# A change to a kernel

A Trainium2 kernel in raw Bass. Each change is traced through the code before it is run; then its result is given, and at the end why.

## The inputs

From the reference program:

~~~python
D_MODEL = 1024
BATCH = 1
SEQ = 256
DEPTH = 2
GRID_W = 64
CTX_LEN = 256
HEAD_DIM = 64
ROPE_THETA = 10000.0
EPS = 1e-6
NEG_INF = -1e30
Q_BLOCK = 128
POOL_GROUPS = 4
POOL_GROUP_DIM = 64
POOL_DIM = POOL_GROUPS * POOL_GROUP_DIM
POOL_WINDOWS = (2, 4, 8, 16)
B_Q_HEADS = 12
B_KV_HEADS = 4
D_IN_EVEN = POOL_DIM + (B_Q_HEADS + 2 * B_KV_HEADS) * HEAD_DIM
D_MIX_EVEN = POOL_DIM + B_Q_HEADS * HEAD_DIM
C_Q_HEADS = 16
C_KV_HEADS = 4
WINDOW = 128
D_IN_ODD = (C_Q_HEADS + 2 * C_KV_HEADS) * HEAD_DIM
D_MIX_ODD = C_Q_HEADS * HEAD_DIM
PEER_HEADS = 8
PEER_NKEYS = 128
PEER_N_EXPERTS = PEER_NKEYS * PEER_NKEYS
PEER_DKEY = 256
PEER_TOPK = 16
PEER_CHUNK = 128
N_EVEN = (DEPTH + 1) // 2
N_ODD = DEPTH // 2
kernel_name = "hybrid_pool_gqa_swa_peer_dit"
_drawn_inputs = setup_inputs
def setup_inputs(seed: int = 0) -> dict:
    key = jax.random.key(seed)
    ks = jax.random.split(key, 24)
    D = D_MODEL
    nrm = jax.random.normal
    f32 = jnp.float32
    return {
        "x": nrm(ks[0], (BATCH, SEQ, D), f32),
        "c": nrm(ks[1], (BATCH, D), f32),
        "ctx": nrm(ks[2], (BATCH, CTX_LEN, D), f32),
        "c_ctx": nrm(ks[3], (D,), f32),
        "ada_w": nrm(ks[4], (DEPTH, D, 6 * D), f32) * (0.5 * D ** -0.5),
        "ada_b": nrm(ks[5], (DEPTH, 6 * D), f32) * 0.02,
        "norm1_g": 1.0 + 0.05 * nrm(ks[6], (DEPTH, D), f32),
        "norm2_g": 1.0 + 0.05 * nrm(ks[7], (DEPTH, D), f32),
        "final_g": 1.0 + 0.05 * nrm(ks[8], (D,), f32),
        "e_w_in": nrm(ks[9], (N_EVEN, D, D_IN_EVEN), f32) * D ** -0.5,
        "e_q_norm_g": 1.0 + 0.05 * nrm(ks[10], (N_EVEN, HEAD_DIM), f32),
        "e_k_norm_g": 1.0 + 0.05 * nrm(ks[11], (N_EVEN, HEAD_DIM), f32),
        "e_pool_w": nrm(ks[12], (N_EVEN, POOL_GROUPS, POOL_GROUP_DIM, POOL_GROUP_DIM), f32) * POOL_GROUP_DIM ** -0.5,
        "e_pool_scale": 1.0 + 0.1 * nrm(ks[13], (N_EVEN, POOL_DIM), f32),
        "e_w_out": nrm(ks[14], (N_EVEN, D_MIX_EVEN, D), f32) * D_MIX_EVEN ** -0.5,
        "o_w_in": nrm(ks[15], (N_ODD, D, D_IN_ODD), f32) * D ** -0.5,
        "o_sink": nrm(ks[16], (N_ODD, C_Q_HEADS), f32) * 0.5,
        "o_w_out": nrm(ks[17], (N_ODD, D_MIX_ODD, D), f32) * D_MIX_ODD ** -0.5,
        "p_w_q": nrm(ks[18], (DEPTH, D, PEER_HEADS * PEER_DKEY), f32) * D ** -0.5,
        "p_keys1": nrm(ks[19], (DEPTH, PEER_NKEYS, PEER_DKEY // 2), f32) * (PEER_DKEY // 2) ** -0.5,
        "p_keys2": nrm(ks[20], (DEPTH, PEER_NKEYS, PEER_DKEY // 2), f32) * (PEER_DKEY // 2) ** -0.5,
        "p_u": nrm(ks[21], (DEPTH, PEER_N_EXPERTS, D), f32) * D ** -0.5,
        "p_v": nrm(ks[22], (DEPTH, PEER_N_EXPERTS, D), f32),
    }
def setup_inputs(seed=0):
    import zlib
    import numpy as np
    out = dict(_drawn_inputs(seed))
    spreads = {}
    factors = {'e_q_norm_g': 3.848, 'e_k_norm_g': 4.708, 'o_sink': 32.169}
    for name, (base, spread) in spreads.items():
        noise = np.random.default_rng([zlib.crc32(name.encode()), seed]).standard_normal(out[name].shape)
        drawn = base * np.exp(spread * noise) if base else spread * noise
        out[name] = jnp.asarray(drawn.astype(out[name].dtype))
    for name, factor in factors.items():
        out[name] = (out[name] * factor).astype(out[name].dtype)
    return out
~~~

## The kernel

This version passes the check below. Parts that the changes do not touch are left out, as marked.

~~~python
from contextlib import ExitStack
import concourse.bass as bass
from concourse import mybir
F32 = mybir.dt.float32
U32 = mybir.dt.uint32
I32 = mybir.dt.int32
ALU = mybir.AluOpType
ACT = mybir.ActivationFunctionType
AX = mybir.AxisListType
P = 128
# ... lines 11 to 17 stand in the diff
QOFF = (256, 0)
KOFF, VOFF, DIN = 1024, 1280, 1536
CW = 512
# ... lines 21 to 34 left out
SCALE = HD ** -0.5
LOWEST = -3.0e38
MASKED = -1e30 / SCALE
SH1, SC1, G1, SH2, SC2, G2 = range(6)
HALVES = 12
PAIR01 = 9
ORDER = ((2, 3, 0, 1), (0, 1))
ALONE = (False, True)
HEAD_FIRST = False
def units(l):
    return [(tt, h) for tt in range(2) for h in range(0, QH[l], 2)]
def att_close(l, st, lo, n, between):
    s = [("attA", l, st, lo), ("attA", l, st, lo + 1), ("attM", l, st, lo), ("attM", l, st, lo + 1), ("attR", l, st, lo)]
    for i in range(lo, n):
        s += [("attA", l, st, i + 2)] if i + 2 < n else []
        s += [("attB", l, st, i)]
        s += [("attC", l, st, i - 1)] if i > lo else []
        s += [("attM", l, st, i + 2)] if i + 2 < n else []
        s += [("attR", l, st, i + 1)] if i + 1 < n else []
        s += [("attV", l, st, i - 1)] if i > lo else []
        s += between.get(i, [])
    return s + [("attC", l, st, n - 1), ("attV", l, st, n - 1)]
def att_wide(f, l, st, start, lo, hi):
    for i in range(lo, hi):
        n = start + i - lo
        f.setdefault(n + 3, []).append(("attV", l, st, i))
        f.setdefault(n + 2, []).extend([("attR", l, st, i), ("attB", l, st, i), ("attC", l, st, i)])
        f.setdefault(n + 1, []).append(("attM", l, st, i))
        f.setdefault(n, []).append(("attA", l, st, i))
# ... lines 64 to 89 left out
def first_choice(l, tiles, then=()):
# ... lines 91 to 127 left out
def fills0():
# ... lines 129 to 206 left out
    put(f, 102, ("hT", 1, 1, (0,)))
    for n, c in zip((103, 105, 107), (2, 0, 1)):
        put(f, n, ("in", 1, c, (0,)))
# ... lines 210 to 224 stand in the diff
    return s + first_choice(1, first)
def fills1():
    first, second = (0,), (1,)
# ... lines 228 to 260 left out
    return f
SCHEDULE = front0() + gather_stages(0, fills0()) + front1() + gather_stages(1, fills1()) + [("normA", 1, 3, 1), ("normB", 1, 3, 1)]
AT = {s: i for i, s in enumerate(SCHEDULE)}
# ... lines 264 to 270 stand in the diff
    w = []
    for i, s in enumerate(SCHEDULE):
        k, n = s[0], []
        if k == "prep":
            n = [(("rows",), "act", i, 1), (("keys",), "act", i, 1)]
        elif k in ("ada", "in", "poolA", "poolB"):
            n = [(s, "act", i, len(s[3]) if k == "in" else 1)]
        elif k == "adaT":
            n = [(s, "dve", AT[("adaD",) + s[1:]], 1)]
        elif k == "hT":
            n = [(s + (jj,), "act", i, 1) for jj in range(2 * len(s[3]))]
        elif k == "tqk":
            n = [(s + (j,), "act", i, 1) for j in range(2 if s[3] == "q" else 1)]
# ... lines 284 to 292 stand in the diff
            n = [(s, "dve", AT[("outD",) + s[1:]], len(s[2]))]
        elif k == "score":
            n = [(s + (a, h), "act", i, 1) for a in "QR" for h in s[3]]
        elif k == "ixT":
            n = [(s, "dve", AT[("ixD",) + s[1:]], 1)]
# ... lines 298 to 305 left out
    banks, before, user, freed = {}, {}, {}, {b: (-1, b) for b in range(4)}
# ... lines 307 to 311 left out
        before[name] = sorted({user[x] for x in b if x in user}, key=str)
# ... lines 313 to 323 left out
LAST_USE = {first: last for last, first in KEPT.items()}
# ... lines 325 to 334 left out
    sums = [AT["experts", l, ORDER[l][0], 1, 0] for l in range(DEPTH)]
# ... lines 336 to 339 left out
        at, last = AT[name[:-1]], AT[LAST_USE.get(name[:-1], name[:-1])]
# ... lines 341 to 358 left out
class Count:
    def __init__(self, sem, names):
        self.sem, self.pos = sem, {n: i + 1 for i, n in enumerate(names)}
    def at(self, *name):
        return self.pos[name]
def program(nc, t):
# ... lines 365 to 367 left out
    with es:
        def sb(name, shape, dt=F32):
            return es.enter_context(nc.sbuf_tensor(name, shape, dt))
        def sem(name):
            return es.enter_context(nc.semaphore(name))
        X = sb("X", [P, 4, D])
        H = sb("H", [P, 4, D])
        HT = sb("HT", [P, KC, 4 * P])
        BC = sb("BC", [P, 5, D])
        SCR = sb("SCR", [P, 4096])
# ... lines 378 to 381 left out
        BCF = BC[:, 0:3, :].rearrange("p a b -> p (a b)")
        QKVL = BCF.rearrange("p (t n) -> p t n", t=2)
        QNC = BCF[:, 0:1536].rearrange("p (t n) -> p t n", t=2)
        UN = RING[:, 2, 0:512].rearrange("p (t n) -> p t n", t=2)
        KN = [r_.rearrange("p (t n) -> p t n", t=2) for r_ in (RING[:, 2, 512:1024], H[:, 0, 0:512])]
        VC = sb("VC", [P, 2, 256])
        KTS = [[r_.rearrange("p (c n) -> p c n", c=NKV) for r_ in rows]
               for rows in ((BC[:, 3, :], H[:, 1, :]), (H[:, 1, :], BC[:, 4, :]))]
        YT = [[r_.rearrange("p (c n) -> p c n", c=8) for r_ in rows]
              for rows in ((H[:, 0, :], SCR[:, 1024:2048], RING[:, 0, :], H[:, 0, :] if ALONE[0] else RING[:, 1, :]),
                           (H[:, 0, :], SCR[:, 3072:4096] if ALONE[1] else SCR[:, 0:1024]))]
        SC = SCR[:, :].rearrange("p (t s n) -> p t s n", t=2, s=16)
        PR = {(0, CTX): SCR[:, 2048:3072], (0, LAT): SCR[:, 0:1024], (1, LAT): SCR[:, 2048:4096]}
        PT = {(0, CTX): SCR[:, 3072:4096], (0, LAT): H[:, 3, :], (1, LAT): H[:, 2:4, :].rearrange("p a b -> p (a b)")}
# ... lines 396 to 401 stand in the diff
        OH3 = OHR[:, :].rearrange("p (k n) -> p k n", n=NCAND)
        OH = OH3.rearrange("p (h k) n -> p h k n", h=2)
        T2 = OHR[:, 0:1280]
        R1 = H[0:96, 0, 512:640]
        R2 = H[0:48, 0, 640:768]
        CT = sb("CT", [P, 144])
# ... lines 408 to 412 left out
        MOD = sb("MOD", [P, DEPTH, 48, 2])
# ... lines 414 to 416 left out
        PS = sb("PS", [P, 2])
        ident = sb("ident", [P, P])
        MK = sb("MK", [P, 2, P])
# ... lines 420 to 448 left out
        A = sb("A", [P, 2, TOPK])
        GA = sb("GA", [P, 2, TOPK])
        WT = sb("WT", [P, 2, TOPK])
        acc = es.enter_context(nc.psum_tensor("acc", [P, 2, D], F32))
        wk = es.enter_context(nc.psum_tensor("wk", [P, 4, 512], F32))
# ... lines 454 to 458 left out
        act_evac, dve_evac = sem("act_evac"), sem("dve_evac")
# ... lines 460 to 462 left out
        sumsq = Count(sem("sumsq"), norms)
        sqrted = Count(sem("sqrted"), norms)
        normed = Count(sem("normed"), [s[1:] for s in named("normB")])
        ropes = named("rope")
        hsumsq = Count(sem("hsumsq"), [s for s in ropes if s[4] == 0])
# ... lines 468 to 476 stand in the diff
        chosen = Count(sem("chosen"), topks)
        scores_used = Count(sem("scores_used"), topks)
        u_in = [sem(f"u_in{i}") for i in range(NU)]
        v_in = [sem(f"v_in{i}") for i in range(NV)]
        dotted, gelud, weighted, vsum, updated = (sem(n) for n in ("dotted", "gelud", "weighted", "vsum", "updated"))
        dch, ach = sem("dch"), sem("ach")
# ... lines 483 to 486 left out
        def evac(name):
            if name in act_count:
                return act_evac, act_count[name]
            if name in dve_count:
                return dve_evac, dve_count[name]
            return expd.sem, expd.at(*name[1:])
        def made(name):
            return product, work[name] + 1
# ... lines 495 to 506 stand in the diff
                return WR[:, slot, :, :]
            if slot in RSLOTS:
                r = 2 * RSLOTS.index(slot)
# ... lines 510 to 512 left out
            r = EARLY_ROWS[slot - WSLOTS]
            return RING[:, r:r + 2, :].rearrange("p a b -> p (a b)").rearrange("p (k n) -> p k n", k=KC // 2)
        def block_used(name):
            name = LAST_USE.get(name[:-1], name[:-1]) + name[-1:]
# ... lines 517 to 522 stand in the diff
            return next(s for s in named("hT") if s[1:3] == (l, which) and tile in s[3])
        def evicted_in(l, col, tile):
            return evac(next(s for s in named("in") if s[1:3] == (l, col // CW) and tile in s[3]))
        block = es.enter_context(nc.Block())
        @block.sync
        def _(sp):
# ... lines 529 to 534 left out
            for dst, src in rows:
                sp.dma_start(dst, src).then_inc(loaded["rows"], 16)
# ... lines 537 to 541 left out
            for i, name in enumerate(BLOCKS):
                slot, _, before = SLOTS[i]
                if i == 2:
                    sp.dma_start(X[:, 2:4, :], ctx_d[0].rearrange("(a p) d -> p a d", p=P)).then_inc(loaded["ctx"], 16)
# ... lines 546 to 637 left out
        def _(dve):
            last = [None, 0]
            def op(ins, s=None, value=None):
                if s is None:
                    last[1] += 1
                    ins.then_inc(dch, 1)
                    last[0] = (dch, last[1])
                else:
                    ins.then_inc(s, 1)
                    last[0] = (s, value)
            def after():
                dve.wait_ge(*last[0])
            def taken(ins, name):
                op(ins, *evac(name))
            def ready(name):
                dve.wait_ge(*made(name))
# ... lines 654 to 665 left out
            def dots(c, q):
                for s in range(4 * q, 4 * q + 4):
                    dve.wait_ge(u_in[s % NU], 16 * (2 * c + s // NU + 1))
                    nc.vector.scalar_tensor_tensor(out=U[:, s % NU, :], in0=U[:, s % NU, :], scalar=1.0,
                                                   in1=acc[:, 1, :], op0=ALU.mult, op1=ALU.mult,
                                                   accum_out=A[:, c % 2, s:s + 1]).then_inc(dotted, 1)
                last[0] = (dotted, c * TOPK + 4 * q + 4)
            def update(l, tile):
# ... lines 674 to 676 left out
                if n == 0:
                    dve.wait_ge(*evac(("bc", 0, CTX, G2, 1)))
                elif (l, tile) in ((0, 0), (1, 0)):
                    dve.wait_ge(*evac(("bc", l, LAT, G2, 1)))
                nc.vector.tensor_tensor(acc[:, 0, :], acc[:, 0, :], g2, ALU.mult).then_inc(updated, 1)
                dve.wait_ge(updated, 2 * n + 1)
                nc.vector.tensor_tensor(X[:, tile, :], X[:, tile, :], acc[:, 0, :], ALU.add).then_inc(updated, 1)
                last[0] = (updated, 2 * n + 2)
            def expand(out, rows, nh):
                return nc.vector.tensor_tensor(out.rearrange("p h (j k) -> p h j k", j=8),
                                               rows.unsqueeze(2).to_broadcast([P, nh, 8, TOPK]),
                                               M8[:, :].unsqueeze(1).unsqueeze(3).to_broadcast([P, nh, 8, TOPK]), ALU.mult)
            n0, n1 = ((2,) if ALONE[0] else (2, 3)), ((0,) if ALONE[1] else (0, 1))
            norm_after = {(0, 2, 2): ("hT", 0, 1, (2, 3), 3), (0, 2, 3): ("hT", 0, 1, (0, 1) if ALONE[0] else (2, 3), 3),
                          (0, 1, 0): ("hT", 0, 2, n0, 2 * len(n0) - 1), (0, 1, 1): ("hT", 0, 2, n0, 2 * len(n0) - 1),
# ... lines 692 to 698 stand in the diff
                if kind == "prep":
                    op(nc.vector.memset(EPT[:, :], EPS))
                    op(nc.vector.memset(SIL[:, :, :], 0.0))
# ... lines 702 to 708 left out
                    op(nc.vector.tensor_reduce(out=M8[:, :], in_=ident[:, :].rearrange("p (b j) -> p j b", j=8),
                                               axis=AX.X, op=ALU.add))
                    op(nc.vector.tensor_reduce(out=S16[:, :].rearrange("p (r g) -> p r g", r=4),
                                               in_=ident[:, :].rearrange("p (g r j) -> p r g j", g=4, r=4), axis=AX.X, op=ALU.add))
                    op(nc.vector.tensor_reduce(out=SEL[:, :], in_=ident[:, :].rearrange("p (g s) -> p s g", g=4)[:, 0:2, :],
                                               axis=AX.X, op=ALU.add))
# ... lines 715 to 733 left out
                elif kind == "adaD":
# ... lines 735 to 738 left out
                    bias = CT[:, 48 + 48 * l + 4 * k:48 + 48 * l + 4 * k + 4].unsqueeze(2).to_broadcast([P, 4, 2])
                    add = nc.vector.tensor_tensor(cols, bank(name)[:, 0:8].rearrange("p (k s) -> p k s", s=2), bias, ALU.add)
# ... lines 741 to 772 left out
                elif kind == "rope":
# ... lines 774 to 796 left out
                    if st == CTX:
                        dve.wait_ge(loaded["small"], 112)
                        (lo, hi, q), = groups
                        op(nc.vector.tensor_tensor(R, R, GN[:, q, :].unsqueeze(1).to_broadcast([P, nh, HD]), ALU.mult),
                           roped.sem, roped.at(l, tile, which))
# ... lines 802 to 811 left out
                    else:
# ... lines 813 to 818 left out
                        op(nc.vector.tensor_tensor(R, R, a2, ALU.add), roped.sem, roped.at(l, tile, which))
                elif kind == "attM":
# ... lines 821 to 826 left out
                    op(nc.vector.tensor_reduce(out=m[:, 0, :], in_=att_scores(name), axis=AX.X, op=ALU.max))
                    after()
                    if l == 0:
                        op(nc.vector.tensor_scalar(m[:, 1, :], m[:, 0, :], -SCALE, None, ALU.mult),
# ... lines 831 to 846 stand in the diff
                    op(nc.vector.reciprocal(m[:, 2, :], m[:, 2, :]))
                    after()
                    p = probs(PR, l, st, i)
                    for hh in range(2):
# ... lines 851 to 853 left out
                    op(ins, scaled.sem, scaled.at(l, st, i))
                elif kind == "attV":
                    _, l, st, i = s
# ... lines 857 to 863 stand in the diff
                    dve.wait_ge(*evac(("bc", l, tiles[0] // 2, G1, 1)))
                    ready(name)
                    cols = slice(b * CW, (b + 1) * CW)
                    for a in range(len(tiles)):
# ... lines 868 to 874 left out
                elif kind == "topk":
                    _, l, tile, heads, part = s
                    name = s[:4]
                    tt, nh = tile % 2, len(heads)
# ... lines 879 to 883 left out
                    if part == 0:
                        dve.wait_ge(*evac(score_of(l, tile, heads[-1])))
                        topk16([(TV[:, side, h % 2, :], TI[:, side, h % 2, :], SC[:, tt, 2 * h + side, :])
                                for h in heads for side in range(2)])
                        op(nc.vector.tensor_scalar(TF[:, 0, hs, :], TI[:, 0, hs, :], float(NKEYS), float(l * NEXP), ALU.mult, ALU.add),
                           scores_used.sem, scores_used.at(*name))
# ... lines 890 to 950 left out
        def _(act):
            def taken(ins, name):
                ins.then_inc(act_evac, 1)
            def ready(name):
                act.wait_ge(*made(name))
            for s in SCHEDULE:
# ... lines 957 to 972 left out
                elif kind == "hT":
# ... lines 974 to 977 left out
                    for jj in range(2 * len(tiles)):
# ... lines 979 to 981 left out
                        for c in range(each):
                            j = each * jj + c
                            ins = nc.scalar.activation(HT[:, j, tiles[0] * P:tiles[0] * P + n], bank(name)[:, c * n:c * n + n], ACT.Identity,
                                                       bias=MOD[:, l, shift * 8 + j, st:st + 1],
                                                       scale=MOD[:, l, scale * 8 + j, st:st + 1])
                        taken(ins, name)
                elif kind == "in":
                    _, l, c, tiles = s
# ... lines 990 to 995 left out
                    for a, tile in enumerate(tiles):
                        tt = tile % 2
# ... lines 998 to 1008 left out
                elif kind == "poolB":
# ... lines 1010 to 1012 left out
                    for tt in range(2):
                        ins = nc.scalar.activation(YT[0][2 * st + tt][o:o + 64, g // 2, :], bank(s)[o:o + 64, tt * P:tt * P + P], ACT.Copy,
                                                   scale=PS[o:o + 64, g // 2:g // 2 + 1])
                    taken(ins, s)
                elif kind == "rope" and s[4] == 0:
                    act.wait_ge(hsumsq.sem, hsumsq.at(*s))
                    nh = {"qk": 16, "q": 12, "k": 4}[s[3]]
                    nc.scalar.activation(HS[:, 0:nh], HS[:, 0:nh], ACT.Sqrt, bias=EPT[:, :], scale=1.0 / HD).then_inc(hsqrt.sem, 1)
                elif kind == "tqk":
                    _, l, tile, which = s
                    cols = slice(tile * P, tile * P + P)
                    if (l, tile // 2) == (1, CTX):
                        act.wait_ge(updated, 4)
                    for j in range(2 if which == "q" else 1):
                        ready(s + (j,))
                        n = min(4, QH[l] // 2 - 4 * j) if which == "q" else NKV
                        dst = HT[:, 4 * j:4 * j + n, cols] if which == "q" else KTS[l][tile // 2][:, :, (tile % 2) * P:(tile % 2) * P + P]
                        taken(nc.scalar.activation(dst, bank(s + (j,))[:, 0:n * P].rearrange("p (c n) -> p c n", c=n), ACT.Copy), s + (j,))
                elif kind == "attM":
# ... lines 1032 to 1056 stand in the diff
                    if (l, v) == (1, G2):
                        act.wait_ge(updated, 8)
                    if (l, st, v) == (0, LAT, G1):
                        act.wait_ge(*evac(("out", 0, (3,) if ALONE[0] else (2, 3), D // CW - 1)))
                    if (l, v) == (1, G1):
                        act.wait_ge(*evac(("out", 0, (0, 1), D // CW - 1)))
# ... lines 1063 to 1065 left out
                elif kind == "score":
                    _, l, tiles, heads = s
# ... lines 1068 to 1073 left out
                    for h in heads:
                        ready(s + ("R", h))
                        if was:
                            act.wait_ge(scores_used.sem, max(scores_used.at(*choice(was[0], x, h)) for x in was[1:]))
                        taken(nc.scalar.activation(SC[:, t0:t0 + n, 2 * h:2 * h + 2, :],
                                                   bank(s + ("R", h))[:, 0:2 * n * P].rearrange("p (a s n) -> p a s n", a=n, s=2), ACT.Copy), s + ("R", h))
                elif kind == "topk" and s[4] == 2:
                    act.wait_ge(shifted.sem, shifted.at(*s[:4]))
                    sv = SV[:, s[3][0] % 2:s[3][-1] % 2 + 1, :]
                    nc.scalar.activation(sv, sv, ACT.Exp).then_inc(texp.sem, 1)
# ... lines 1084 to 1091 left out
        def _(pe):
            n_work = [0]
            def begin(name):
                i = work[name]
                assert i == n_work[0], (name, WORK[n_work[0]])
                n_work[0] += 1
                for b in BEFORE[name]:
                    pe.wait_ge(*evac(b))
                return bank(name) if BANKS[name] else None
            def done(ins):
                ins.then_inc(product, 1)
# ... lines 1103 to 1106 left out
            def tr(out, in_, k=P):
                return nc.tensor.transpose(out, in_, ident[0:k, 0:k])
# ... lines 1109 to 1124 left out
            for s in SCHEDULE:
# ... lines 1126 to 1158 left out
                elif kind == "hT":
                    _, l, which, tiles = s
# ... lines 1161 to 1170 left out
                elif kind == "in":
                    _, l, c, tiles = s
                    pe.wait_ge(*evac(turned_in(l, 1, tiles[-1]) + (2 * len(turned_in(l, 1, tiles[-1])[3]) - 1,)))
# ... lines 1174 to 1183 left out
                elif kind == "tqk":
                    _, l, tile, which = s
                    st, tt = tile // 2, tile % 2
                    if (l, st) == (1, CTX):
                        pe.wait_ge(*evicted_in(l, KOFF, tile))
                    else:
                        pe.wait_ge(roped.sem, roped.at(l, tile, "qk" if (l, tile, "qk") in roped.pos else which))
                    for j in range(2 if which == "q" else 1):
                        o = begin(s + (j,))
                        for i in range(4 * j, min(4 * j + 4, QH[l] // 2)) if which == "q" else range(NKV):
# ... lines 1194 to 1197 left out
                            else:
                                src = QKVL[:, tt, KOFF + i * HD:KOFF + (i + 1) * HD] if st == LAT else KN[l][:, tt, i * HD:(i + 1) * HD]
                                for q0 in (0, 64):
                                    ins = nc.tensor.matmul(o[q0:q0 + 64, cols], src, ident[:, :], start=True, stop=True)
                        done(ins)
                elif kind == "attA":
# ... lines 1204 to 1223 stand in the diff
                    done(ins)
                elif kind == "attB":
# ... lines 1226 to 1264 stand in the diff
                    q0 = 64 * (g % 2)
                    pe.wait_ge(loaded["pm"], 16 if st == CTX else 32)
                    pe.wait_ge(*evicted_in(0, 0, 2 * st))
                    o = begin(s)
# ... lines 1269 to 1272 left out
                elif kind == "poolB":
                    _, st, g = s
                    q0 = 64 * (g % 2)
                    pe.wait_ge(loaded["small"], 112)
                    pe.wait_ge(*evac(("poolA", st, g)))
                    o = begin(s)
                    done(nc.tensor.matmul(o[q0:q0 + 64, 0:256], PW[q0:q0 + 64, g // 2, :], PL[st][q0:q0 + 64, g // 2, :], start=True, stop=True))
                elif kind == "bc":
                    _, l, st, v = s
                    pe.wait_ge(*evac(("adaT", l, 2 * v + 1)))
                    for hf in range(2):
                        o = begin(s + (hf,))
                        for i in range(4):
                            j = 4 * hf + i
                            ins = nc.tensor.matmul(o[:, i * P:i * P + P], MOD[:, l, v * 8 + j, st:st + 1].to_broadcast([P, P]), ident[:, :],
                                                   start=True, stop=True)
                        done(ins)
# ... lines 1290 to 1296 stand in the diff
                    for jh in range(2):
                        w = weights(s + (jh,))
                        for a, tile in enumerate(tiles):
# ... lines 1300 to 1305 left out
                elif kind == "score":
                    _, l, tiles, heads = s
                    n = len(tiles) * P
                    pe.wait_ge(*evac(turned_in(l, 2, tiles[-1]) + (2 * len(turned_in(l, 2, tiles[-1])[3]) - 1,)))
# ... lines 1310 to 1318 left out
                    for h in heads:
                        pe.wait_ge(*evac(s + ("Q", h)))
# ... lines 1321 to 1327 left out
                elif kind == "ixT":
                    _, l, tile, heads = s
                    pe.wait_ge(chosen.sem, chosen.at("topk", l, tile, heads))
# ... lines 1331 to 1366 left out
    for axis, coord in enumerate((pos // grid_w, pos % grid_w)):
# ... lines 1368 to 1397 left out
~~~

## The check

Each version is built for the chip and then run in the instruction-level simulator with its race detector on. The run must end, and the outputs must be finite and agree with the reference within bounds. A version can fail by a data race, a semaphore race, a deadlock, NaN or inf, wrong values, a read of memory that it has not written, or a refusal by the build. The simulator fills memory that was never written with NaN and refuses most reads of bytes that still belong to an earlier tile.

## Change 1, to the kernel above

~~~diff
--- before.py
+++ after.py
@@ -11,7 +11,7 @@
 D = 1024
 KC = D // P
 DEPTH = 2
-LAT, CTX = 0, 1
+LAT, CTX, PART = 0, 1, 2
 HD = 64
 NKV = 4
 QH = (12, 16)
@@ -210,15 +210,16 @@
     put(f, 110, ("rope", 1, 0, "qk", 1))
     put(f, 111, ("rope", 1, 0, "qk", 2))
     put(f, 113, ("tqk", 1, 0, "q"), ("tqk", 1, 0, "k"))
+    att_wide(f, 1, PART, 114, 0, 8)
     return f
 def front1():
     lat, second = (0, 1), (1,)
     first = (0,) if ALONE[1] else lat
     s = [("normA", 1, 1, 1), ("ada", 1, 4), ("ada", 1, 5), ("normB", 1, 1, 1), ("hT", 1, 1, second), ("adaT", 1, 4), ("adaT", 1, 5),
          ("in", 1, 2, second), ("adaD", 1, 4), ("adaD", 1, 5), ("ada", 1, 6), ("rope", 1, 1, "k", 1), ("rope", 1, 1, "k", 2), ("tqk", 1, 1, "k")]
-    att = att_close(1, LAT, 0, 8, {1: [("ada", 1, 7)], 2: [("adaT", 1, 7), ("adaD", 1, 7)]})
-    n = att.index(("attR", 1, LAT, 0)) + 1
-    s += att[:n] + [("adaT", 1, 6), ("adaD", 1, 6), ("bc", 1, LAT, G1)] + att[n:]
+    s += [("restA", 0), ("restM", 0), ("restA", 1), ("restM", 1), ("adaT", 1, 6), ("adaD", 1, 6), ("bc", 1, LAT, G1), ("ada", 1, 7)]
+    s += [("restR", 0), ("restB", 0), ("restR", 1), ("restC", 0), ("restB", 1), ("restV", 0), ("restC", 1), ("restV", 1)]
+    s += [("adaT", 1, 7), ("adaD", 1, 7)]
     s += [("out", 1, first, 0), ("outD", 1, first, 0), ("out", 1, first, 1), ("outD", 1, first, 1),
           ("normA", 1, 2, 0), ("ada", 1, 8), ("ada", 1, 9), ("adaT", 1, 8), ("normB", 1, 2, 0), ("adaD", 1, 8),
           ("hT", 1, 2, first), ("adaT", 1, 9), ("adaD", 1, 9)]
@@ -264,7 +265,7 @@
 def named(*kinds):
     return [s for s in SCHEDULE if s[0] in kinds]
 def wide(l, st, i):
-    return (l, st) == (0, LAT) or (ALONE[l] and units(l)[i][0] == 1)
+    return st != CTX
 def chunk0(l, t):
     return 32 * l + PH * ORDER[l].index(t)
 def work_order():
@@ -284,9 +285,15 @@
         elif k == "attA":
             n = [(s, "exp", AT[("attM",) + s[1:]], PAIR01 if wide(*s[1:]) else 0)]
         elif k == "attB":
-            n = [(s + (hh,), "act", i, 1) for hh in range(2)] if s[2] == LAT and wide(*s[1:]) else [(s + (0,), "act", i, 1 if s[2] == CTX else PAIR01)]
+            n = [(s + (hh,), "act", i, 1) for hh in range(2 if wide(*s[1:]) else 1)]
         elif k == "attC":
             n = [(s, "dve", AT[("attV",) + s[1:]], 1)]
+        elif k == "restA":
+            n = [(s, "exp", AT["restM", s[1]], 0)]
+        elif k == "restB":
+            n = [(s + (b,), "act", i, 1) for b in range(2)]
+        elif k == "restC":
+            n = [(s, "dve", AT["restV", s[1]], 1)]
         elif k == "bc":
             n = [(s + (hf,), "act", i, 1) for hf in range(2)]
         elif k == "out":
@@ -396,6 +403,11 @@
         PR, PT = [{k: v.rearrange("p (r h n) -> p r h n", h=2, n=256 if k[1] == CTX else 512) for k, v in b.items()} for b in (PR, PT)]
         PM = SCR[:, 0:2048].rearrange("p (i g n) -> p i g n", i=2, g=4)
         PL = [r_.rearrange("p (g n) -> p g n", g=2) for r_ in (H[:, 2, 512:1024], RING[:, 9, 0:512])]
+        PR[1, PART], PT[1, PART] = PR[1, LAT], PT[1, LAT]
+        YP = SCR[:, 0:1024]
+        M1, L1, MN, AL, SN, RN = (SCR[:, 1024 + 16 * k:1040 + 16 * k] for k in range(6))
+        P2 = SCR[:, 2048:4096].rearrange("p (h n) -> p h n", h=16)
+        PT2 = H[:, 2:4, :].rearrange("p a b -> p (a b)").rearrange("p (h n) -> p h n", h=16)
         CG = H[:, 2, 0:512].rearrange("p (t q c n) -> p t q c n", t=2, q=2, c=2)
         PW = sb("PW", [P, 2, HD])
         OHR = sb("OHR", [P, 2 * TOPK * NCAND])
@@ -468,9 +480,10 @@
         hsqrt = Count(sem("hsqrt"), [s for s in ropes if s[4] == 0])
         rope_end = {(s[1], s[2], s[3]): s[4] for s in ropes}
         roped = Count(sem("roped"), [s[1:4] for s in ropes if s[4] == rope_end[s[1:4]]])
-        maxed = Count(sem("maxed"), [s[1:] for s in named("attM")])
-        expd = Count(sem("expd"), [s[1:] for s in named("attM")])
-        scaled = Count(sem("scaled"), [s[1:] for s in named("attR")])
+        maxed = Count(sem("maxed"), [s[1:] for s in named("attM", "restM")])
+        expd = Count(sem("expd"), [s[1:] for s in named("attM", "restM")])
+        scaled = Count(sem("scaled"), [s[1:] for s in named("attR", "restR")])
+        rescaled = Count(sem("rescaled"), [s[1:] for s in named("restR")])
         topks = [s[:4] for s in named("topk") if s[4] == 0]
         shifted = Count(sem("shifted"), topks)
         texp = Count(sem("texp"), topks)
@@ -495,12 +508,12 @@
         def bank(name, n=0):
             return wk[:, BANKS[name][n], :]
         def probs(buffers, l, st, i):
-            return buffers[l, st][:, 0 if st == LAT and wide(l, st, i) else i % 2, :, :]
+            return buffers[l, st][:, 0 if wide(l, st, i) else i % 2, :, :]
         def att_scores(name):
             l, st, i = name[1:]
             if wide(l, st, i):
-                return wk[:, 0:2, 0:256 if st == CTX else 512]
-            return acc[:, i % 2, :].rearrange("p (h n) -> p h n", h=2)[:, :, 0:256 if st == CTX else 512]
+                return wk[:, 0:2, 0:384 if st == PART else 512]
+            return acc[:, i % 2, :].rearrange("p (h n) -> p h n", h=2)[:, :, 0:256]
         blk = {n: i for i, n in enumerate(BLOCKS)}
         def slot_rows(slot):
             if slot < WSLOTS:
@@ -517,6 +530,10 @@
             if name[-1] == 0 and name[0] != "score":
                 return first_half, [b for b in BLOCKS if b[-1] == 0 and b[0] != "score"].index(name) + 1
             return made(name[:-1] + (("Q", name[3][-1]) if name[0] == "score" else ()))
+        def attended(l, st, tiles):
+            if (l, tiles) == (1, (0,)):
+                return "restC", 1
+            return "attC", l, st, max(i for i, (tt, _) in enumerate(units(l)) if 2 * st + tt in tiles)
         def score_of(l, tile, h):
             return next(s + ("R", h) for s in named("score") if s[1] == l and tile in s[2] and h in s[3])
         def turned_in(l, which, tile):
@@ -692,7 +709,7 @@
                           (0, 2, 0): ("attC", 0, LAT, 11), (0, 2, 1): ("attC", 0, LAT, 11),
                           (1, 1, 2): ("hT", 0, 2, (0, 1), 3), (1, 1, 3): ("hT", 0, 2, (0, 1), 3),
                           (1, 1, 0): ("hT", 1, 1, (2, 3), 3), (1, 1, 1): ("hT", 1, 1, (2, 3), 3),
-                          (1, 2, 0): ("attC", 1, LAT, 8 * len(n1) - 1), (1, 2, 1): ("attC", 1, LAT, 8 * len(n1) - 1),
+                          (1, 2, 0): ("restC", 1), (1, 2, 1): ("attC", 1, LAT, 15),
                           (1, 3, 0): ("attC", 1, LAT, 15), (1, 3, 1): ("hT", 1, 2, (1,) if ALONE[1] else n1, 1 if ALONE[1] else 3)}
             for s in SCHEDULE:
                 kind = s[0]
@@ -831,16 +848,21 @@
                            maxed.sem, maxed.at(l, st, i))
                     else:
                         sink = SK[:, h:h + 2]
-                        op(nc.vector.scalar_tensor_tensor(out=m[:, 0, :], in0=m[:, 0, :], scalar=SCALE, in1=sink,
+                        top = M1[:, h:h + 2] if st == PART else m[:, 0, :]
+                        op(nc.vector.scalar_tensor_tensor(out=top, in0=m[:, 0, :], scalar=SCALE, in1=sink,
                                                           op0=ALU.mult, op1=ALU.max))
                         after()
-                        op(nc.vector.tensor_tensor(m[:, 3, :], sink, m[:, 0, :], ALU.subtract))
-                        op(nc.vector.tensor_scalar(m[:, 1, :], m[:, 0, :], -1.0, None, ALU.mult),
+                        op(nc.vector.tensor_tensor(m[:, 3, :], sink, top, ALU.subtract))
+                        op(nc.vector.tensor_scalar(m[:, 1, :], top, -1.0, None, ALU.mult),
                            maxed.sem, maxed.at(l, st, i))
                 elif kind == "attR":
                     _, l, st, i = s
                     m = STM[:, i % 4, :, :]
                     dve.wait_ge(expd.sem, expd.at(l, st, i))
+                    if st == PART:
+                        h = units(l)[i][1]
+                        op(nc.vector.tensor_tensor(L1[:, h:h + 2], m[:, 2, :], m[:, 3, :], ALU.add), scaled.sem, scaled.at(l, st, i))
+                        continue
                     if l == 1:
                         op(nc.vector.tensor_tensor(m[:, 2, :], m[:, 2, :], m[:, 3, :], ALU.add))
                         after()
@@ -857,7 +879,40 @@
                     tt, h = units(l)[i]
                     name = ("attC", l, st, i)
                     ready(name)
-                    taken(nc.vector.tensor_copy(YT[l][2 * st + tt][:, (2 if l == 0 else 0) + h // 2, :], bank(name)[:, 0:P]), name)
+                    out = YP[:, h * HD:(h + 2) * HD] if st == PART else YT[l][2 * st + tt][:, (2 if l == 0 else 0) + h // 2, :]
+                    taken(nc.vector.tensor_copy(out, bank(name)[:, 0:P]), name)
+                elif kind == "restM":
+                    _, a = s
+                    h8 = slice(8 * a, 8 * a + 8)
+                    ready(("restA", a))
+                    op(nc.vector.tensor_reduce(out=RN[:, h8], in_=acc[:, a, :].rearrange("p (h n) -> p h n", h=8), axis=AX.X, op=ALU.max))
+                    after()
+                    op(nc.vector.scalar_tensor_tensor(out=MN[:, h8], in0=RN[:, h8], scalar=SCALE, in1=M1[:, h8], op0=ALU.mult, op1=ALU.max))
+                    after()
+                    op(nc.vector.tensor_tensor(AL[:, h8], M1[:, h8], MN[:, h8], ALU.subtract))
+                    op(nc.vector.tensor_scalar(RN[:, h8], MN[:, h8], -1.0, None, ALU.mult), maxed.sem, maxed.at(a))
+                elif kind == "restR":
+                    _, a = s
+                    h8 = slice(8 * a, 8 * a + 8)
+                    dve.wait_ge(expd.sem, expd.at(a))
+                    op(nc.vector.tensor_tensor(L1[:, h8], L1[:, h8], AL[:, h8], ALU.mult))
+                    after()
+                    op(nc.vector.tensor_tensor(L1[:, h8], L1[:, h8], SN[:, h8], ALU.add))
+                    after()
+                    op(nc.vector.reciprocal(L1[:, h8], L1[:, h8]))
+                    after()
+                    op(nc.vector.tensor_tensor(P2[:, h8, :], P2[:, h8, :], L1[:, h8].unsqueeze(2).to_broadcast([P, 8, P]), ALU.mult),
+                       scaled.sem, scaled.at(a))
+                    op(nc.vector.tensor_tensor(AL[:, h8], AL[:, h8], L1[:, h8], ALU.mult))
+                    after()
+                    yp = YP[:, a * 512:a * 512 + 512].rearrange("p (h n) -> p h n", h=8)
+                    op(nc.vector.tensor_tensor(yp, yp, AL[:, h8].unsqueeze(2).to_broadcast([P, 8, HD]), ALU.mult),
+                       rescaled.sem, rescaled.at(a))
+                elif kind == "restV":
+                    _, a = s
+                    name = ("restC", a)
+                    ready(name)
+                    taken(nc.vector.tensor_copy(YT[1][0][:, 4 * a:4 * a + 4, :], bank(name).rearrange("p (c n) -> p c n", c=4)), name)
                 elif kind == "outD":
                     _, l, tiles, b = s
                     name = ("out",) + s[1:]
@@ -1032,25 +1087,39 @@
                     _, l, st, i = s
                     name = ("attA", l, st, i)
                     m = STM[:, i % 4, :, :]
-                    if (l, i) == (1, 0):
+                    if (st, i) == (PART, 0):
                         act.wait_ge(scores_used.sem, scores_used.at(*choice(0, 1, 7)))
                     act.wait_ge(maxed.sem, maxed.at(l, st, i))
                     if l == 1:
                         nc.scalar.activation(m[:, 3, :], m[:, 3, :], ACT.Exp).then_inc(ach, 1)
                     for hh in range(2):
-                        ins = nc.scalar.activation(probs(PR, l, st, i)[:, hh, :], att_scores(name)[:, hh, :], ACT.Exp,
+                        ins = nc.scalar.activation(probs(PR, l, st, i)[:, hh, 0:384 if st == PART else None], att_scores(name)[:, hh, :], ACT.Exp,
                                                    bias=m[:, 1, hh:hh + 1], scale=SCALE, accum_out=m[:, 2, hh:hh + 1])
                     ins.then_inc(expd.sem, 1)
                 elif kind == "attB":
                     _, l, st, i = s
-                    if st == LAT and wide(l, st, i):
+                    if wide(l, st, i):
+                        n = 384 if st == PART else 512
                         for hh in range(2):
                             ready(s + (hh,))
-                            taken(nc.scalar.activation(probs(PT, l, st, i)[:, hh, :], bank(s + (hh,)), ACT.Copy), s + (hh,))
+                            taken(nc.scalar.activation(probs(PT, l, st, i)[:, hh, 0:n], bank(s + (hh,))[:, 0:n], ACT.Copy), s + (hh,))
                     else:
                         ready(s + (0,))
-                        src = bank(s + (0,)).rearrange("p (h n) -> p h n", h=2) if st == CTX else wk[:, 0:2, :]
-                        taken(nc.scalar.activation(probs(PT, l, st, i), src, ACT.Copy), s + (0,))
+                        taken(nc.scalar.activation(probs(PT, l, st, i), bank(s + (0,)).rearrange("p (h n) -> p h n", h=2), ACT.Copy), s + (0,))
+                elif kind == "restM":
+                    _, a = s
+                    act.wait_ge(maxed.sem, maxed.at(a))
+                    nc.scalar.activation(AL[:, 8 * a:8 * a + 8], AL[:, 8 * a:8 * a + 8], ACT.Exp).then_inc(ach, 1)
+                    for h in range(8 * a, 8 * a + 8):
+                        ins = nc.scalar.activation(P2[:, h, :], acc[:, a, (h % 8) * P:(h % 8 + 1) * P], ACT.Exp, bias=RN[:, h:h + 1], scale=SCALE,
+                                                   accum_out=SN[:, h:h + 1])
+                    ins.then_inc(expd.sem, 1)
+                elif kind == "restB":
+                    _, a = s
+                    for b in range(2):
+                        ready(s + (b,))
+                        h0 = 8 * a + 4 * b
+                        taken(nc.scalar.activation(PT2[:, h0:h0 + 4, :], bank(s + (b,)).rearrange("p (h n) -> p h n", h=4), ACT.Copy), s + (b,))
                 elif kind == "bc":
                     _, l, st, v = s
                     dst = G1B if v == G1 else G2B[st]
@@ -1204,20 +1273,21 @@
                     _, l, st, i = s
                     tt, h = units(l)[i]
                     group = QH[l] // NKV
-                    pe.wait_ge(*evac(("tqk", l, 2 * st + tt, "q", 1)))
-                    for tile in (2, 3) if st == CTX else (0, 1, 2, 3):
-                        pe.wait_ge(*evac(("tqk", l, tile, "k", 0)))
+                    tile = tt if st == PART else 2 * st + tt
+                    pe.wait_ge(*evac(("tqk", l, tile, "q", 1)))
+                    for k_tile in {CTX: (2, 3), LAT: (0, 1, 2, 3), PART: (0, 2, 3)}[st]:
+                        pe.wait_ge(*evac(("tqk", l, k_tile, "k", 0)))
                     begin(s)
                     if not wide(l, st, i) and i >= 2:
                         pe.wait_ge(*evac(s[:3] + (i - 2,)))
                     o = att_scores(s)
-                    for k0, stk in (((256, CTX), (0, LAT)) if st == LAT else ((0, CTX),)):
+                    for k0, stk, nk in {CTX: ((0, CTX, 256),), LAT: ((256, CTX, 256), (0, LAT, 256)), PART: ((0, CTX, 256), (256, LAT, 128))}[st]:
                         for hh in range(2):
                             q0 = 64 * hh
-                            ins = nc.tensor.matmul(o[:, hh, k0:k0 + 256], HT[q0:q0 + 64, h // 2, (2 * st + tt) * P:(2 * st + tt + 1) * P],
-                                                   KTS[l][stk][q0:q0 + 64, (h + hh) // group, :], start=True,
-                                                   stop=not (l == 1 and stk == LAT))
-                    if l == 1:
+                            ins = nc.tensor.matmul(o[:, hh, k0:k0 + nk], HT[q0:q0 + 64, h // 2, tile * P:(tile + 1) * P],
+                                                   KTS[l][stk][q0:q0 + 64, (h + hh) // group, 0:nk], start=True,
+                                                   stop=not (l == 1 and st == stk == LAT))
+                    if (l, st) == (1, LAT):
                         m0 = P * (1 - tt)
                         for hh in range(2):
                             ins = nc.tensor.matmul(o[:, hh, m0:m0 + P], ident[:, :], MK[:, tt, :], start=False, stop=True)
@@ -1226,39 +1296,71 @@
                     _, l, st, i = s
                     pe.wait_ge(scaled.sem, scaled.at(l, st, i))
                     p = probs(PR, l, st, i)
-                    nkc = 4 if st == LAT else 2
-                    each = st == LAT and wide(l, st, i)
-                    if not each:
-                        o = begin(s + (0,))
-                        o = o.rearrange("p (h n) -> p h n", h=2) if st == CTX else wk[:, 0:2, :]
                     for hh in range(2):
-                        if each:
+                        if hh == 0 or wide(l, st, i):
                             o = begin(s + (hh,))
-                        for kc in range(nkc):
-                            ins = tr(o[:, kc * P:kc * P + P] if each else o[:, hh, kc * P:kc * P + P], p[:, hh, kc * P:kc * P + P])
-                        if each:
+                        for kc in range({CTX: 2, LAT: 4, PART: 3}[st]):
+                            k0 = kc * P if wide(l, st, i) else (2 * hh + kc) * P
+                            ins = tr(o[:, k0:k0 + P], p[:, hh, kc * P:kc * P + P])
+                        if hh == 1 or wide(l, st, i):
                             done(ins)
-                    if not each:
-                        done(ins)
                 elif kind == "attC":
                     _, l, st, i = s
                     tt, h = units(l)[i]
                     group = QH[l] // NKV
                     p = probs(PT, l, st, i)
-                    pe.wait_ge(*evac(("attB", l, st, i, 1 if st == LAT and wide(l, st, i) else 0)))
+                    pe.wait_ge(*evac(("attB", l, st, i, 1 if wide(l, st, i) else 0)))
                     pe.wait_ge(*evicted_in(l, VOFF, 2))
-                    for tile in range(2) if st == LAT else ():
+                    for tile in {CTX: (), LAT: (0, 1), PART: (0,)}[st]:
                         pe.wait_ge(*evicted_in(l, VOFF, tile))
                     o = begin(s)
-                    nkc = 4 if st == LAT else 2
-                    for kc in range(nkc):
+                    ctx_keys = [VC[:, a, :] for a in range(2)]
+                    lat_keys = [QKVL[:, a, VOFF:VOFF + 256] for a in range(2)]
+                    chunks = {CTX: ctx_keys, LAT: lat_keys + ctx_keys, PART: ctx_keys + lat_keys[0:1]}[st]
+                    order = [(kc, hh) for hh in range(2) for kc in range(3)] if st == PART else [(kc, hh) for kc in range(len(chunks)) for hh in range(2)]
+                    for kc, hh in order:
+                        v, q0, kv = chunks[kc], 64 * hh, (h + hh) // group
+                        v_h, p_h = v[:, kv * HD:(kv + 1) * HD], p[:, hh, kc * P:kc * P + P]
+                        if st == PART:
+                            ins = nc.tensor.matmul(o[:, q0:q0 + 64], p_h, v_h, start=(kc == 0), stop=(kc == len(chunks) - 1))
+                        else:
+                            ins = nc.tensor.matmul(o[q0:q0 + 64, 0:P], v_h, p_h, start=(kc == 0), stop=(kc == len(chunks) - 1))
+                    done(ins)
+                elif kind == "restA":
+                    _, a = s
+                    pe.wait_ge(updated, 8)
+                    begin(s)
+                    for b in range(2):
+                        nc.tensor.matmul(acc[:, a, b * 512:b * 512 + 512], ident[:, :], MK[:, 0, :].unsqueeze(1).to_broadcast([P, 4, P]),
+                                         start=True, stop=False)
+                    pe.wait_ge(*evac(("tqk", 1, 1, "k", 0)))
+                    for h in range(8 * a, 8 * a + 8):
+                        q0 = 64 * (h % 2)
+                        ins = nc.tensor.matmul(acc[:, a, (h % 8) * P:(h % 8 + 1) * P], HT[q0:q0 + 64, h // 2, 0:P],
+                                               KTS[1][LAT][q0:q0 + 64, h // (QH[1] // NKV), P:2 * P], start=False, stop=True)
+                    done(ins)
+                elif kind == "restB":
+                    _, a = s
+                    pe.wait_ge(scaled.sem, scaled.at(a))
+                    for b in range(2):
+                        o = begin(s + (b,))
+                        for k in range(4):
+                            ins = tr(o[:, k * P:k * P + P], P2[:, 8 * a + 4 * b + k, :])
+                        done(ins)
+                elif kind == "restC":
+                    _, a = s
+                    pe.wait_ge(*evac(("restB", a, 1)))
+                    pe.wait_ge(rescaled.sem, rescaled.at(a))
+                    pe.wait_ge(*evicted_in(1, VOFF, 1))
+                    o = begin(s)
+                    for u in range(4):
+                        y = o[:, u * P:u * P + P]
                         for hh in range(2):
-                            q0 = 64 * hh
-                            kv = (h + hh) // group
-                            v = QKVL[:, kc, VOFF + kv * HD:VOFF + (kv + 1) * HD] if st == LAT and kc < 2 else \
-                                VC[:, kc % 2, kv * HD:(kv + 1) * HD]
-                            ins = nc.tensor.matmul(o[q0:q0 + 64, 0:P], v, p[:, hh, kc * P:kc * P + P],
-                                                   start=(kc == 0), stop=(kc == nkc - 1))
+                            h = 8 * a + 2 * u + hh
+                            kv = h // (QH[1] // NKV)
+                            nc.tensor.matmul(y[64 * hh:64 * hh + 64, :], QKVL[:, 1, VOFF + kv * HD:VOFF + (kv + 1) * HD], PT2[:, h, :],
+                                             start=True, stop=False)
+                        ins = nc.tensor.matmul(y, YP[:, (4 * a + u) * P:(4 * a + u + 1) * P], ident[:, :], start=False, stop=True)
                     done(ins)
                 elif kind == "poolA":
                     _, st, g = s
@@ -1290,7 +1392,7 @@
                 elif kind == "out":
                     _, l, tiles, b = s
                     st = tiles[0] // 2
-                    pe.wait_ge(*evac(("attC", l, st, max(i for i, (tt, _) in enumerate(units(l)) if 2 * st + tt in tiles))))
+                    pe.wait_ge(*evac(attended(l, st, tiles)))
                     if l == 0:
                         pe.wait_ge(*evac(("poolB", st, 3)))
                     begin(s)
~~~

### Trace

1. The hunks, in order.
- `PART = 2`: a new stream index.
- `fills0`: `att_wide(f, 1, PART, 114, 0, 8)` fills slots 114 to 124.
- `front1`: `att_close(1, LAT, 0, 8)` gives way to `restA/M/R/B/C/V` for a = 0, 1.
- `wide` becomes `st != CTX`.
- `work_order`: `restA` takes 0 `wk` banks; `restB` takes one bank for each of its two parts; `restC` takes one.
- Views: `YP` = `SCR[:, 0:1024]`, `M1..RN` = `SCR[:, 1024:1120]`, `P2` = `SCR[:, 2048:4096]`, `PT2` = `H[:, 2:4]`.
- `maxed`, `expd` and `scaled` gain names; `rescaled` is new.
- `probs`, `att_scores` (384 columns), `attended`, `norm_after`.
- DVE: `M1`, `L1`, `YP` for PART; `restM`, `restR`, `restV`.
- ACT: the `scores_used` wait moves to (PART, 0); `restM`, `restB`.
- PE: `attA/B/C` for PART; `restA` into `acc`; `restB`, `restC`; `out` waits on `attended`.

2. Does the single `PR`/`PT` slot survive the PART pipeline? Unit i has n = 114 + i. Slot 116 receives `attR, attB, attC` of unit 0, then `attM` of unit 1, then `attA` of unit 2. Slot 123 has R, B, C of unit 7, and slot 124 has its `attV`. ACT runs `attB` i with `ready(s + (hh,))` before the Exp of unit i+1, so PE has finished reading `PR`. ACT's `PT` write for i+1 waits on a `product` count behind `attC` i, and the Trainium skill, "TensorE: Matmul & The Clock Gate", states that matmuls end in program order. PE's `attB` waits on `scaled`, raised by the `L1` add behind `dve.wait_ge(expd.sem, ...)`. The chain holds.

3. Widths. `attA` PART writes columns 0:256 (context keys) and 256:384 (tile 0 keys) of `wk` bank hh. Exp, the three transposes and the copy `[:, 0:n]` all cover 0:384. `chunks` is `ctx_keys + lat_keys[0:1]`, the same order. No unwritten column is read.

4. PSUM flags in `attC` PART. `order` has hh outermost: (0,0), (1,0), (2,0), then (0,1), (1,1), (2,1). The `start` of head 1 clears the bank's bits only after head 0's sum is complete. With `p_h` stationary the output is [128 queries, 64], copied to `YP[:, h * HD:(h + 2) * HD]`; h = 14 ends at column 1024.

5. Aliases. `SC` t=0 is `SCR[:, 0:2048]` (under `YP` and `M1..RN`), t=1 is 2048:4096 (under `PR` and `P2`). ACT's first `PR` write waits on `scores_used.at(*choice(0, 1, 7))`. The slot of that `topk` is in lines left out. `M1` is written for h = 0..14 in pairs, `L1` likewise, so all 16 columns exist before `restM` and `restR`. `PT2` is written after `ready(("restB", a, b))`, behind the `hT` reads of `H` on PE. `norm_after[(1, 2, 0)]` now names `("restC", 1)`, the last reader of `PT2`. The destination of `normB` is left out.

6. Counters. `s[1:]` of `("restM", 0)` is `(0,)`, and `maxed.at(a)` looks up `(a,)`. `evac(("restA", a))` falls to `expd.at(a)`. Each name is raised once, in schedule order, by one engine. `ach` gains two increments; any waits on it are in lines left out.

7. DVE and ACT in `restM`/`restR`. `RN` is reduced, `after()`, `MN`, `after()`, then `AL` and the rewritten `RN`, whose op carries `maxed`. ACT waits on `maxed.at(a)` before it reads `acc[:, a]`, so DVE's read of those two banks is over. `restA` 1 writes the other two banks while `restM` 0 reads. In `restR` every read of `L1` follows an `after()`, and the `yp` scale follows the `after()` on `AL`. `restC` waits on both `evac(("restB", a, 1))` and `rescaled`. Every operand is SBUF or a single PSUM input.

8. The arithmetic. The old code for tt = 0 put `MK[:, 0, :]` at `m0 = 128`, the keys of tile 1; `restA` applies it to `KTS[1][LAT][..., P:2 * P]`, the same keys. `MN = max(SCALE*RN, M1)` stays finite because `M1` is at least the sink. The sum is `L1*AL + SN`, with the sink term inside `L1`. Masked entries give exp of about -1e30, which is 0. The merge matches one softmax.

9. Flags in `restC`. For u = 0, `y[0:64]` and `y[64:128]` start in different quadrants (column tiles, K = 128). The matmul of `YP` against `ident` then adds the transposed partial onto set bits. The `start` for u = 1 clears bits after group 0 has finished, and data stay. u = 3 ends at column 512, one bank.

10. `restA`, by hand. `pe.wait_ge(updated, 8)` follows the fourth layer-0 update of `acc[:, 0, :]`. The two mask matmuls write 512 fp32 each with `start=True`, so the score matmuls add onto the mask. Then, for a = 0:
- h = 0: `q0 = 0`, operands on partitions 0:64, output `acc[:, 0, 0:128]`.
- h = 1: `q0 = 64`, operands on partitions 64:128, output `acc[:, 0, 128:256]`.
- h = 2, 3: q0 = 0, 64, columns 256:512, still the first bank.
- h = 4..7: the same alternation in the second bank; a = 1 repeats it up to h = 15.

Each output has M = 128 and covers all four quadrants.

11. Do consecutive matmuls of that loop collide? The TensorE page says the row tile comes from the operands' start partition, and that matmuls in distinct row groups run concurrently, starting a few ns apart. Program order of start and end therefore does not keep h = 0 and h = 1 apart. The Trainium skill, "PSUM — Partial Sum Buffer", states that different row tiles cannot access one bank at the same time, that software must synchronise them, and that two such writes into one bank and quadrant raise the collision error. The loop has no wait: the only waits stand before it, and `done(ins)` comes after h = 8a + 7. By contrast, `attA` sends q0 = 0 and q0 = 64 to `o[:, 0]` and `o[:, 1]`, two banks. The pair h = 0, h = 1 is an unsynchronised write of two row tiles into one bank, present on every schedule.

12. Remaining places. `attB` CTX keeps `(2 * hh + kc) * P`, the old layout. `attended(1, LAT, (0,))` gives `("restC", 1)`; `restV` 0 precedes it on DVE, so all eight chunks of `YT[1][0]` are written. `attended(1, LAT, (1,))` gives unit 15 as before. The removed `att_close` took `ada`/`adaT`/`adaD` 7 with it, and all three reappear in order. No SBUF tensor is added. The bank allocator and the range of fill slots are in lines left out.

13. Weighing. Steps 2 to 9 close on printed lines. The one fault that follows from printed lines is step 11: alternating row tiles writing the same `acc` bank in `restA` 0 with nothing between them. It is met after the PART pipeline, before any output depends on it. The version should fail there as a PSUM bank conflict. A pass remains possible if the detector treats queue order on PE as sufficient.

Verdict before the run: it fails with a data race (chance of passing: 30 in 100).

### Result

The version failed with a data race.

~~~text
PsumBankConflict: PSUM bank conflict (core 0): PE WRITE(acc) and the earlier PE WRITE(acc) both use PSUM bank 0, partitions 0-31, and nothing orders them: the earlier instruction is PE instruction #2617 and engine PE is only synchronized with PE instructions through #2614. PSUM collision: two Tensor Engine matmuls from different row tiles (stationary operands at SBUF partitions 0 and 64, tiling mode 64x128) write the same PSUM bank quadrant (partitions 0-127 and 0-127) without ordering. The PE array runs different row tiles of one tiling mode concurrently; on trn2 this is NRT error 1004 (PSUM_COLLISION) at 4 or more fp32 columns per matmul and silently wrong sums at 1-2 columns.
Prior Instruction I-16499 :  PE Matmult wait:S[act_evac]>=214 out=[dt.float32@acc_set:[[2048, 128], [1, 128]]] in=[dt.float32@H_set+1152:[[4096, 64], [1, 128]], dt.float32@HT_set:[[4096, 64], [1, 128]]] start_tensor_calc=False stop_tensor_calc=True tile_size=(64, 128) tile_position=(0, 0) 
Current Instruction I-16500 :  PE Matmult out=[dt.float32@acc_set+128:[[2048, 128], [1, 128]]] in=[dt.float32@H_set+263296:[[4096, 64], [1, 128]], dt.float32@HT_set+262144:[[4096, 64], [1, 128]]] start_tensor_calc=False stop_tensor_calc=True tile_size=(64, 128) tile_position=(64, 0) 
~~~

## Trying a fix

Step 11 found this fault. I-16499 writes `acc` columns 0:128 from row tile 0, I-16500 columns 128:256 from row tile 64, both in bank 0. Parity must select the bank, and both readers must follow that layout.

~~~diff
--- before.py
+++ after.py
@@ -886,5 +886,6 @@
                     h8 = slice(8 * a, 8 * a + 8)
                     ready(("restA", a))
-                    op(nc.vector.tensor_reduce(out=RN[:, h8], in_=acc[:, a, :].rearrange("p (h n) -> p h n", h=8), axis=AX.X, op=ALU.max))
+                    op(nc.vector.tensor_reduce(out=RN[:, h8].rearrange("p (c q) -> p c q", q=2),
+                                               in_=acc[:, a, :].rearrange("p (q c n) -> p c q n", q=2, c=4), axis=AX.X, op=ALU.max))
                     after()
                     op(nc.vector.scalar_tensor_tensor(out=MN[:, h8], in0=RN[:, h8], scalar=SCALE, in1=M1[:, h8], op0=ALU.mult, op1=ALU.max))
@@ -1112,5 +1113,6 @@
                     nc.scalar.activation(AL[:, 8 * a:8 * a + 8], AL[:, 8 * a:8 * a + 8], ACT.Exp).then_inc(ach, 1)
                     for h in range(8 * a, 8 * a + 8):
-                        ins = nc.scalar.activation(P2[:, h, :], acc[:, a, (h % 8) * P:(h % 8 + 1) * P], ACT.Exp, bias=RN[:, h:h + 1], scale=SCALE,
+                        c = 4 * (h % 2) + h % 8 // 2
+                        ins = nc.scalar.activation(P2[:, h, :], acc[:, a, c * P:(c + 1) * P], ACT.Exp, bias=RN[:, h:h + 1], scale=SCALE,
                                                    accum_out=SN[:, h:h + 1])
                     ins.then_inc(expd.sem, 1)
@@ -1337,5 +1339,6 @@
                     for h in range(8 * a, 8 * a + 8):
                         q0 = 64 * (h % 2)
-                        ins = nc.tensor.matmul(acc[:, a, (h % 8) * P:(h % 8 + 1) * P], HT[q0:q0 + 64, h // 2, 0:P],
+                        c = 4 * (h % 2) + h % 8 // 2
+                        ins = nc.tensor.matmul(acc[:, a, c * P:(c + 1) * P], HT[q0:q0 + 64, h // 2, 0:P],
                                                KTS[1][LAT][q0:q0 + 64, h // (QH[1] // NKV), P:2 * P], start=False, stop=True)
                     done(ins)
~~~

Even heads now fill the first bank of `acc[:, a, :]` and odd heads the second, so no two 64-row tiles share a bank. The 512-column mask is the same in every block, and `RN` and `P2` keep head order through the permuted reads. No semaphore count or allocation changes. The remaining risk is a fault behind this one, in `restB`, `restC` or the left-out buffer uses, none of which the failed run is known to have reached. Chance of passing: 72 in 100.

The patched version stopped with an error in the simulator.

~~~text
RuntimeError: I-16501: start=False matmul into acc outside an open accumulation group in that PSUM bank (none started, already stopped, or the data belongs to another group): missing start=True?
~~~

### A second try, on top of the first

The run shows that the bank conflict is gone at the matmul that raised it, and that a second fault behind it now shows. The first try's layout stays. In `restA` 0 the mask matmul opens one accumulation group per bank with `stop=False`. The score matmul of h = 0 carries `stop=True` and closes the group of the first bank; h = 1, I-16500, closes that of the second. I-16501 is h = 2: it writes columns 128:256 of the first bank with `start=False`, after that stop. Change 1 set this off with `stop=True` on every head. The repair tried here closes each bank's group once, at its last head: h % 8 = 6 for the even heads' bank and 7 for the odd heads' bank. A new `start=True` would clear the bits and lose the mask.

~~~diff
--- before.py
+++ after.py
@@ -1341,5 +1341,5 @@
                         c = 4 * (h % 2) + h % 8 // 2
                         ins = nc.tensor.matmul(acc[:, a, c * P:(c + 1) * P], HT[q0:q0 + 64, h // 2, 0:P],
-                                               KTS[1][LAT][q0:q0 + 64, h // (QH[1] // NKV), P:2 * P], start=False, stop=True)
+                                               KTS[1][LAT][q0:q0 + 64, h // (QH[1] // NKV), P:2 * P], start=False, stop=(h % 8 >= 6))
                     done(ins)
                 elif kind == "restB":
~~~

Each bank now gets one opening mask matmul, four scores inside the open group, and one stop, before `done(ins)` lets a reader in. The old `attA` likewise closed a bank's group with a matmul over part of its columns. Counts and values stay. What remains is `restC`, where one matmul over 128 partitions closes two groups opened on 64 each, and the left-out buffer uses after it; either could hold another fault. Chance of passing: 73 in 100.

The patched version passed the check.

The run confirms the parity layout and `stop=(h % 8 >= 6)` together, neither alone; the patched version was not run on a chip. The layout cures the collision with no added wait and gives up nothing of the change. The stop hunk answers a rule of the simulator: the skill's PSUM page measures no hardware effect of that flag, so on a chip this hunk repairs nothing. The first try placed the remaining risk in `restB`, `restC` or the left-out buffer uses, but the second fault lay in `restA` itself. The risk forecast for `restC` and the left-out buffer uses did not show.

## Why change 1 failed

The deciding rule comes from the Trainium skill, "PSUM — Partial Sum Buffer": different row tiles may not write one bank at the same time, and software must order them. A chip would be harmed: at 128 columns per matmul the skill gives error 1004. Before the change `attA` wrote `o[:, hh, ...]`, one bank per row tile.

Behind it stood a second rule, the simulator's: here, in `restA`, a matmul with `start=False` needs an accumulation group still open in its bank, so only the last matmul of each bank's group may carry `stop=True`.

The trace in hindsight. Step 11 decided the collision, on the columns counted in step 10. Two sentences of the trace are false as written without touching a fault. Step 7 says that every read of `L1` in `restR` follows an `after()`, but the first read, `L1 * AL`, has only `dve.wait_ge(expd.sem, expd.at(a))` before it in `restR`; the patched version keeps that line. Step 13 says that steps 2 to 9 close on printed lines, but steps 5 and 6 rest in part on lines left out.

The doubt in step 13 is settled: queue order on PE does not satisfy the detector between row tiles. The trace named no second fault. Step 10 followed the `start` flags of `restA` and not its `stop=True` on every head, which the second run refused. That line is printed, so step 13 is also false where it calls step 11 the one fault that follows from printed lines.

Steps 5, 6 and 12 left points open on omitted lines (the `topk` slot, the destination of `normB`, waits on `ach`, the allocator, the fill range), and step 10 read `updated` 8 without the lines that call `update`. The patched version leaves all that code unchanged, so the simulator raises nothing there; on a chip it was not run.

To carry over. When a change packs matmuls that contract over fewer than 128 partitions into a shared PSUM tensor, list each matmul's operand start partition beside its output bank. Matmuls from different row tiles of one tiling mode whose outputs share a 32-partition quadrant need different banks, or a wait or an explicit drain between them, since program order on TensorE does not separate them. In the same list mark where each accumulation group starts and stops: one stop, at its last matmul, which the simulator checks.
